# A change to a kernel

A Trainium2 kernel in raw Bass. Each change is traced through the code before it is run; then its result is given, and at the end why.

## The inputs

From the reference program:

~~~python
D_MODEL = 1024
BATCH = 1
SEQ = 512
DEPTH = 2
N_EVEN = (DEPTH + 1) // 2
N_ODD = DEPTH // 2
ALPHA = (2 * DEPTH) ** 0.25
BETA = (8 * DEPTH) ** -0.25
LN_EPS = 1e-5
SC_WIDTH = D_MODEL
SC_KERNEL = 3
SSM_INNER = D_MODEL
SSM_HEADDIM = 64
SSM_HEADS = SSM_INNER // SSM_HEADDIM
SSM_GROUPS = 2
SSM_STATE = 128
SSM_CONV = 4
SSM_CHUNK = 128
SSM_XBC = SSM_INNER + 2 * SSM_GROUPS * SSM_STATE
MIX0_IN = 3 * SC_WIDTH + SSM_INNER + SSM_XBC + SSM_HEADS
MIX0_OUT = SC_WIDTH + SSM_INNER
FOX_HEADS = 16
FOX_HEADDIM = D_MODEL // FOX_HEADS
FOX_WIDTH = FOX_HEADS * FOX_HEADDIM
FOX_IN = 3 * FOX_WIDTH + FOX_HEADS
FOX_BLOCK = 128
D_FF = 2816
FFN_KERNEL = 3
DEPTH_2 = 1
HEAD_DIM = 64
DIFF_HEADS = 8
DIFF_VDIM = 2 * HEAD_DIM
NSA_HEADS = 16
NSA_GROUPS = 4
NSA_HPG = NSA_HEADS // NSA_GROUPS
CMP_BLOCK = 32
CMP_STRIDE = 16
CMP_HIDDEN = 256
SEL_BLOCK = 64
SEL_TOP = 16
WINDOW = 512
FORCED_SCORE = 1e4
D_FF_2 = 4 * D_MODEL
ROPE_THETA = 10000.0
EPS = 1e-6
Q_BLOCK = 128
def setup_inputs(seed=0):
    out = dict(first_inputs(seed))
    for name, value in second_inputs(seed + 1).items():
        if name != "x":
            out[name + "_2"] = value
    return out
def setup_inputs(seed=0):
    import zlib
    import numpy as np
    out = dict(_drawn_inputs(seed))
    spreads = {}
    factors = {'ssm_conv_b': 5.913,
     'ssm_d': 2.97,
     'ssm_norm_g': 8.0,
     'ffn_conv_b': 8.0,
     'ln_mix_g_2': 3.545,
     'diff_q_norm_g_2': 6.493,
     'diff_k_norm_g_2': 6.451,
     'diff_lambda_q1_2': 7.604,
     'diff_lambda_k1_2': 6.443,
     'diff_lambda_q2_2': 3.028,
     'diff_subln_g_2': 7.355,
     'nsa_q_norm_g_2': 8.0,
     'nsa_k_norm_g_2': 8.0,
     'cmp_pos_k_2': 8.0,
     'cmp_pos_v_2': 3.751,
     'ln_mlp_g_2': 3.297}
    for name, (base, spread) in spreads.items():
        noise = np.random.default_rng([zlib.crc32(name.encode()), seed]).standard_normal(out[name].shape)
        drawn = base * np.exp(spread * noise) if base else spread * noise
        out[name] = __import__('jax').numpy.asarray(drawn.astype(out[name].dtype))
    for name, factor in factors.items():
        out[name] = (out[name] * factor).astype(out[name].dtype)
    return out
~~~

## The kernel

This version passes the check below. Parts that the changes do not touch are left out, as marked.

~~~python
import math
from collections import namedtuple
from contextlib import ExitStack
import numpy as np
import concourse.bass as bass
from concourse import mybir
F32, F32R, BF16 = mybir.dt.float32, mybir.dt.float32r, mybir.dt.bfloat16
ALU = mybir.AluOpType
ACT = mybir.ActivationFunctionType
AX = mybir.AxisListType.X
P = 128
SEQ, DM = 512, 1024
NC_ = SEQ // P
KT = DM // P
# ... lines 15 to 17 left out
HEADS, HD = 16, 64
# ... lines 19 to 21 left out
FT = DFF // P
# ... lines 23 to 26 left out
NSA_G = 4
HPG = HEADS // NSA_G
MASKED = -1e30
LAMBDA_INIT = 0.8 - 0.6 * math.exp(0.0)
ds = bass.ds
def build(nc, A, out):
# ... lines 33 to 43 left out
    def sems(prefix, names):
        return namedtuple(prefix, names)(*[sem(f"{prefix}_{n}") for n in names.split()])
# ... lines 46 to 57 left out
    X = place("X", [P, KT, SEQ])
    XH = place("XH", [P, KT, SEQ], F32R)
    XL = place("XL", [P, KT, SEQ], F32R)
    IDF = place("IDF", [P, P])
    ONES = place("ONES", [P, P])
    IDB = place("IDB", [P, P], BF16)
    MROW = place("MROW", [P, P], BF16)
    MCOL = place("MCOL", [P, P], BF16)
    PCOL = place("PCOL", [P, 608])
# ... lines 67 to 70 left out
    TINY = place("TINY", [P, 512])
    EPS = place("EPS", [P, 2])
    NM = place("NM", [P, 16])
    RS = place("RS", [P, 16])
    RW = place("RW", [P, 16])
# ... lines 76 to 79 left out
    GT = place("GT", [P, NC_, 48])
# ... lines 81 to 84 left out
    def a_(name, kb, shape, dt=F32):
        size = int(np.prod(shape[1:])) * (2 if dt == BF16 else 4)
        assert arena + kb * 1024 + size <= nc.sbuf_usable_end, (name, (nc.sbuf_usable_end - arena) / 1024)
        return place(name, shape, dt, at=arena + int(kb * 1024))
    PS = ctx.enter_context(nc.psum_tensor("PS", [P, 8, 512], F32))
    C_SC, C_SSM, C_SSMB, C_NG, C_MG2, C_ML2, C_SUB = 0, 24, 72, 84, 92, 100, 108
    C_LMG, C_LMB, C_LFG, C_LFB = 128, 144, 160, 176
    C_FW, C_FB = 256, 520
# ... lines 93 to 102 left out
    def lo(dve, b, U, i, u):
# ... lines 104 to 106 left out
    def mm3(pe, o, wh, wl, ah, al, first, last, rhs_is_weight=False):
# ... lines 108 to 125 left out
    def unit_tm(pe, b, U, i, u, banks, k0, before=None, tile_ready=None):
# ... lines 127 to 139 left out
    def flat(ap):
        return ap.rearrange("p a b -> p (a b)")
# ... lines 142 to 188 left out
    for name, U, bodies, _ in STREAM:
# ... lines 190 to 198 left out
    def loop(e, name, body, peel=0, peel_last=False):
        U, n = size[name]
        cut = n - 1 if (name == final or peel_last) else n
        for i in range(peel):
            body(i)
        if cut > peel:
            with e.Fori(peel, cut) as i:
                body(i)
        if cut < n and cut >= peel:
            body(n - 1)
    stage_end = sem("stage_end")
    passed = {}
    def barrier(e, key, wait=True):
# ... lines 212 to 394 left out
    def xbc_act(act):
        act.drain().then_inc(xb.copied, 4)
        act.drain().then_inc(xb.free, 4)
        def body(i):
            for u in range(5):
                if u < 4:
                    hi(act, first["xbc"], 4, i, u)
                    act.wait_ge(xb.conv, 4 * i + u + 1)
                    act.activation(XP[:, u, 3:3 + SEQ], PS[:, u, :], ACT.Copy).then_inc(xb.copied, 1)
# ... lines 404 to 450 left out
    def ln_act(act, s, g, b, split=True):
        square_act(act, s)
        act.wait_ge(s.ssq, s.at.ssq + KT)
        act.activation(LT[:, 3, :], PS[:, 1, :], ACT.Sqrt, bias=EPS[:, 0:1], scale=1.0 / DM).then_inc(s.std, 1)
# ... lines 455 to 460 left out
    def ln_dve(dve, s, g, b, split=True):
# ... lines 462 to 467 left out
        for m in range(KT):
            dve.tensor_tensor(X[:, m, :], X[:, m, :], LT[:, 2, :], ALU.subtract).then_inc(s.cent, 1)
# ... lines 470 to 476 left out
        for m in range(KT):
# ... lines 478 to 483 left out
            dve.tensor_tensor(XL[:, m, :], X[:, m, :], XH[:, m, :], ALU.subtract).then_inc(s.xl, 1)
    def rms_act(act, s, g):
        square_act(act, s)
        act.wait_ge(s.ssq, s.at.ssq + KT)
        act.activation(LT[:, 3, :], PS[:, 1, :], ACT.Sqrt, bias=EPS[:, 1:2], scale=1.0 / DM).then_inc(s.std, 1)
# ... lines 489 to 492 left out
    def rms_dve(dve, s, g, residual):
# ... lines 494 to 504 left out
        for m in range(KT):
# ... lines 506 to 509 left out
            dve.scalar_tensor_tensor(out=XL[:, m, :], in0=LT[:, (5, 6, 0, 1)[m % 4], :], scalar=PCOL[:, g + m:g + m + 1],
                                     in1=XH[:, m, :], op0=ALU.mult, op1=ALU.subtract).then_inc(s.xl, 1)
# ... lines 512 to 529 left out
        loop(pe, name, body, peel=1, peel_last=True)
# ... lines 531 to 550 left out
        loop(pe, name, body, peel=1)
    def ffn_up_act(act, l, s):
# ... lines 553 to 556 left out
        def body(i):
            for u in range(4):
                ring_step(hi, act, name, i, u)
                act.wait_ge(s.conv, s.at.conv + 4 * i + u + 1)
                act.activation(UP[:, u, 2:2 + SEQ], PS[:, u, :], ACT.Copy).then_inc(s.copied, 1)
                if u % 2:
# ... lines 563 to 566 left out
                    act.activation(FH[:, ds(2 * i + jj, 1), :], FY[:, jj:jj + 1, :], ACT.Copy).then_inc(s.hi, 1)
        loop(act, name, body)
    def ffn_up_dve(dve, l, s):
# ... lines 570 to 572 left out
        def body(i):
            for u in range(4):
# ... lines 575 to 577 left out
                col = C_FW + l * 132 + (u % 2) * FT + j
                dve.wait_ge(s.copied, s.at.copied + 4 * i + u + 5)
                tap = [PCOL[:, ds(col + 44 * t, 1)] for t in range(3)]
                bias = PCOL[:, ds(C_FB + l * 44 + (u % 2) * FT + j, 1)]
# ... lines 582 to 623 left out
    nr = [turn(nar, fm=1, copied=1) for _ in range(3)]
# ... lines 625 to 637 left out
    sd = sems("sd", "tr ev dt e w ln dta t1 scan t2 tot acs exps cb xdec st h yo ydone")
    V_, E_, W_, R_, Q_, LN_, DTA, DTV = t64
    DEC = a_("DEC", 63, [P, 4, 64])
    def ssd_pe(pe):
        narrow_pe(pe, nr[0], 4, SW[0], 0, 16, ACST).then_inc(sd.dt, 1)
# ... lines 643 to 647 left out
        for j in range(10):
# ... lines 649 to 653 left out
            last.then_inc(sd.tr, 1)
# ... lines 655 to 681 left out
    def ssd_act(act):
# ... lines 683 to 685 left out
        act.activation(E_, E_, ACT.Exp, scale=-1.0)
# ... lines 687 to 693 left out
        last.then_inc(sd.exps, 1)
    def ssd_dve(dve):
# ... lines 696 to 718 left out
        for j in range(10):
            dve.wait_ge(sd.tr, j + 1)
# ... lines 721 to 737 left out
        dve.wait_ge(sd.exps, 1)
# ... lines 739 to 769 left out
    sh = sems("sh", "sel bc e m y yd")
    def ssdh_pe(pe):
        with pe.Fori(0, GROUPS) as g:
            for i in range(4):
                n = 8 * g + 2 * i
                for hh in range(2):
                    pe.wait_ge(sh.sel, n + hh + 1)
                    pe.wait_ge(sh.e, n + hh + 1)
# ... lines 778 to 785 left out
                for hh in range(2):
                    pe.wait_ge(sh.m, n + hh + 1)
                    pe.wait_ge(sh.yd, n + hh + 1)
# ... lines 789 to 792 left out
    def ssdh_act(act):
        act.drain().then_inc(sh.e, 2)
        act.drain().then_inc(zs.left, 4)
        with act.Fori(0, GROUPS) as g:
            for i in range(4):
                n = 8 * g + 2 * i
                for hh in range(2):
                    act.wait_ge(sh.bc, n + hh + 1)
                    act.wait_ge(sh.yd, n + hh + 1)
                    for c in range(NC_):
                        last = act.activation(EM[:, hh, c * P:(c + 1) * P], PS[:, hh, c * P:(c + 1) * P], ACT.Exp,
                                              bias=DEC[:, 3, ds(c * 16 + n + hh, 1)])
# ... lines 805 to 809 left out
    def ssdh_dve(dve):
        dve.drain().then_inc(sh.yd, 2)
        with dve.Fori(0, GROUPS) as g:
            for i in range(4):
                n = 8 * g + 2 * i
                for hh in range(2):
                    dve.tensor_copy(SELB[:, hh, :],
                                    IDF[0:16, ds(n + hh, 1)].to_broadcast([HEADS, P])).then_inc(sh.sel, 1)
                for hh in range(2):
                    dve.wait_ge(sh.e, n + hh + 3)
# ... lines 820 to 822 left out
                for hh in range(2):
                    dve.wait_ge(sh.y, n + hh + 1)
# ... lines 825 to 838 left out
    def tm_copies(act, name, s, dst, q):
        act.wait_ge(unit_done, first[name] + 4 * q + 4)
        for c in range(NC_):
            act.activation(dst[:, c, 512 * q:512 * q + 512], PS[:, 4 * (q % 2) + c, :], ACT.Copy).then_inc(s.left, 1)
# ... lines 843 to 851 left out
    gn = sems("gn", "u ss std n tr hi lo")
    def gnorm_pe(pe):
        for f in range(KT):
            pe.wait_ge(gn.n, f // 4 + 1)
            if f >= 4:
                pe.wait_ge(gn.lo, f - 3)
            for c in range(NC_):
                last = pe.transpose(PS[:, f % 4, c * P:(c + 1) * P], YB[:, c, f * P:(f + 1) * P], IDF[:, :])
            last.then_inc(gn.tr, 1)
    def gnorm_act(act):
        for g in range(GROUPS):
            for c in range(NC_):
                act.wait_ge(gn.u, g * NC_ + c + 1)
                act.activation(XS[:, c, g * 512:(g + 1) * 512], YB[:, c, g * 512:(g + 1) * 512], ACT.Square,
                               accum_out=TINY[:, g * NC_ + c:g * NC_ + c + 1])
        act.drain()
        act.activation(TINY[:, 8:16], TINY[:, 0:8], ACT.Sqrt, bias=EPS[:, 0:1], scale=1.0 / 512).then_inc(gn.std, 1)
        for f in range(KT):
            act.wait_ge(gn.tr, f + 1)
            act.activation(YH[:, 8 + f, :], PS[:, f % 4, :], ACT.Copy,
                           scale=PCOL[:, C_NG + f:C_NG + f + 1]).then_inc(gn.hi, 1)
    def gnorm_dve(dve):
# ... lines 874 to 885 left out
        for f in range(KT):
            dve.wait_ge(gn.hi, f + 1)
            dve.scalar_tensor_tensor(out=YL[:, 8 + f, :], in0=PS[:, f % 4, :], scalar=PCOL[:, C_NG + f:C_NG + f + 1],
                                     in1=YH[:, 8 + f, :], op0=ALU.mult, op1=ALU.subtract).then_inc(gn.lo, 1)
    def foxqk_pe(pe):
        name, s = "foxqk", fq
        def body(i):
# ... lines 893 to 896 left out
            if at_start(i, 0):
                narrow_pe(pe, nr[1], 4, SW[0], 16, 32, NCUM).then_inc(fg.f, 1)
        loop(pe, name, body, peel=1)
    attn_s = shared("attn", "qz sc mx ex cb tr pt pv ov")
    NP = 4
    LAG = 3
    def attn_turn(loops, n, slots):
        m = loops * n
        return turn(attn_s, qz=loops, sc=m, mx=m, ex=m + slots, tr=m, pt=m, pv=m + 2, ov=m // NC_ + 2)
    def scores_pe(pe, bank, q, k, qb):
        n = (qb + 1) * P
        pe.matmul(PS[:, bank, 0:n], q, k(n), start=True, stop=False)
        return pe.matmul(PS[:, bank, qb * P:n], IDB[:, :], MROW[:, :], start=False, stop=True)
    def attn_pe(pe, s, loops, n, slots, scores, pblock, PTx, value, ready, width):
        pe.drain().then_inc(s.pv, 2)
        with pe.Fori(0, loops) as i:
            B = i * n
            pe.wait_ge(s.qz, s.at.qz + i + 1)
            for t in range(n + LAG + 1):
                if t < n:
                    if slots <= LAG:
                        pe.wait_ge(s.ex, s.at.ex + B + t + 1)
                    scores(i, t).then_inc(s.sc, 1)
                if LAG <= t < n + LAG:
                    k = t - LAG
                    pe.wait_ge(ready[0], ready[1] + B + k)
                    for b in range(k % 4 + 1):
                        last = pe.transpose(PS[:, 4 + k % 2, b * P:(b + 1) * P], pblock(k, b), IDF[:, :])
                    last.then_inc(s.tr, 1)
                if t > LAG:
                    k = t - LAG - 1
                    pe.wait_ge(s.pt, s.at.pt + B + k + 1)
                    if k % NC_ == 0:
                        pe.wait_ge(s.ov, s.at.ov + (n // NC_) * i + k // NC_ + 1)
                    o = slice((k % NC_) * width, (k % NC_ + 1) * width)
                    for b in range(k % 4 + 1):
                        last = pe.matmul(PS[:, 6 + k // NC_ % 2, o], PTx[:, k % 2, b * P:(b + 1) * P], value(i, k, b),
                                         start=b == 0, stop=b == k % 4)
                    last.then_inc(s.pv, 1)
    def attn_act(act, s, loops, n, slots, queries, exps, PTx):
        act.drain().then_inc(s.ex, slots)
        with act.Fori(0, loops) as i:
            B = i * n
            queries(i).then_inc(s.qz, 1)
            for t in range(n + LAG):
                if t >= LAG:
                    k = t - LAG
                    act.wait_ge(s.tr, s.at.tr + B + k + 1)
                    act.wait_ge(s.pv, s.at.pv + B + k + 1)
                    w = (k % 4 + 1) * P
                    act.activation(PTx[:, k % 2, 0:w], PS[:, 4 + k % 2, 0:w], ACT.Copy).then_inc(s.pt, 1)
                if t < n:
                    act.wait_ge(s.mx, s.at.mx + B + t + 1)
                    exps(t).then_inc(s.ex, 1)
    def attn_dve(dve, s, loops, n, maxima, output, combine=None):
        dve.drain().then_inc(s.ov, 2)
        with dve.Fori(0, loops) as i:
            B = i * n
            for t in range(n + LAG + 2):
                if t < n:
                    dve.wait_ge(s.sc, s.at.sc + B + t + 1)
                    maxima(t).then_inc(s.mx, 1)
                if combine is not None and 1 <= t <= n:
                    combine(B, t - 1).then_inc(s.cb, 1)
                k = t - LAG - 2
                if k >= 0 and k % NC_ == NC_ - 1:
                    dve.wait_ge(s.pv, s.at.pv + B + k + 3)
                    output(i, k // NC_).then_inc(s.ov, 1)
    def one_softmax(act, dve, PBx):
        def exps(t):
            w = (t % 4 + 1) * P
            return act.activation(PBx(t, 0, w), PS[:, t % 4, 0:w], ACT.Exp, bias=NM[:, t % 4:t % 4 + 1],
                                  accum_out=RS[:, t % 16:t % 16 + 1])
        def maxima(t):
# ... lines 971 to 976 stand in the diff
    QT = a_("QT", 64, [P, KT, SEQ])
    QZ = a_("QZ", 80, [P, 4, SEQ])
    PB = a_("PB", 88, [P, NP, SEQ])
    PT = a_("PT", 96, [P, 2, SEQ])
    NCUM = a_("NCUM", 100, [HEADS, SEQ])
    ONE16 = a_("ONE16", 102, [HEADS, SEQ])
    fq = turn(left_s, left=2 + 16)
    fv = turn(left_s, left=8)
    fg = sems("fg", "f w ln sp t1 cum row")
    fa = attn_turn(4, 16, 4)
# ... lines 987 to 1002 left out
    def foxqk_stage_act(act):
# ... lines 1004 to 1007 left out
        act.activation(E_, E_, ACT.Exp, scale=-1.0).then_inc(fg.ln, 1)
# ... lines 1009 to 1052 left out
    def head_queries(act, QZx, src, i):
        for h in range(4):
            last = act.activation(QZx[0:HD, h:h + 1, :], src[(h % 2) * HD:(h % 2 + 1) * HD, ds(2 * i + h // 2, 1), :],
                                  ACT.Copy)
        return last
    def fox_act(act):
        exps, _ = one_softmax(act, None, lambda t, a, b: PB[:, t % NP, a:b])
        attn_act(act, fa, 4, 16, 4, lambda i: head_queries(act, QZ, QT, i), exps, PT)
    def fox_dve(dve):
        def output(i, h):
            rw = RW[:, 4 * (h % 2):4 * (h % 2) + 4]
            dve.reciprocal(rw, RS[:, 4 * (h % 4):4 * (h % 4) + 4])
            dve.drain()
            return dve.tensor_tensor(OB[:, :, ds(i * 256 + h * HD, HD)],
                                     PS[:, 6 + h % 2, 0:256].rearrange("p (c d) -> p c d", c=NC_),
                                     rw.unsqueeze(2).to_broadcast([P, NC_, HD]), ALU.mult)
        _, maxima = one_softmax(None, dve, None)
        attn_dve(dve, fa, 4, 16, maxima, output)
    split_s = shared("split", "tr hi lo")
    def split_fm(src, dh, dl, gain=None, const=1.0):
        s = turn(split_s, tr=KT, hi=KT, lo=KT)
        def f_pe(pe):
            for f in range(KT):
                if f >= 4:
                    pe.wait_ge(s.lo, s.at.lo + f - 3)
                for c in range(NC_):
                    last = pe.transpose(PS[:, f % 4, c * P:(c + 1) * P], src[:, c, f * P:(f + 1) * P], IDF[:, :])
                last.then_inc(s.tr, 1)
        def f_act(act):
            for f in range(KT):
                act.wait_ge(s.tr, s.at.tr + f + 1)
                act.activation(dh[:, f, :], PS[:, f % 4, :], ACT.Copy,
                               scale=const if gain is None else gain).then_inc(s.hi, 1)
        def f_dve(dve):
            for f in range(KT):
                dve.wait_ge(s.hi, s.at.hi + f + 1)
                dve.scalar_tensor_tensor(out=dl[:, f, :], in0=PS[:, f % 4, :],
                                         scalar=const if gain is None else gain,
                                         in1=dh[:, f, :], op0=ALU.mult, op1=ALU.subtract).then_inc(s.lo, 1)
        return f_pe, f_act, f_dve, None
# ... lines 1093 to 1115 left out
    def head_ss_chunk(dve, t, ss, TMP):
        _, nh, w = t.shape
# ... lines 1118 to 1122 left out
    def heads_of(T, c0=0, c1=DM):
# ... lines 1124 to 1128 left out
    def rope_stage(items, TABC, TMP, tabs_at, load=False):
        s = turn(rope_s, tab=len(items), ss=1, rt=1)
        at = [0]
# ... lines 1132 to 1143 left out
        def f_dve(dve):
# ... lines 1145 to 1152 left out
            for k, (T, nh, RAB, _) in enumerate(items):
                for c in range(NC_):
                    rope_chunk(dve, T(c), T(c), nh, RAB, c, TINY[:, at[k] + c * nh:at[k] + (c + 1) * nh], TMP)
        return None, f_act, f_dve, f_pool
    fm_s = shared("fm", "tr ev")
    def to_fm(items, act_too=None, dve_too=None, pool_too=None):
        s = turn(fm_s, tr=len(items), ev=len(items))
        def f_pe(pe):
            for k, (src, _, _) in enumerate(items):
                if k >= 4:
                    pe.wait_ge(s.ev, s.at.ev + k - 3)
                for c in range(NC_):
                    last = pe.transpose(PS[:, k % 4, c * P:(c + 1) * P], src(c), IDF[:, :])
                last.then_inc(s.tr, 1)
        def f_act(act):
            for k, (_, dst, scale) in enumerate(items):
# ... lines 1169 to 1175 stand in the diff
            if act_too is not None:
                act_too(act)
        return f_pe, f_act, dve_too, pool_too
    def per(ap, n):
        return ap.rearrange("p (h d) -> p h d", h=n)
    TQ = a_("TQ", 0, [P, NC_, DM])
    TK = a_("TK", 16, [P, NC_, DM])
    DV = a_("DV", 32, [P, NC_, DM])
    DQF = a_("DQF", 48, [P, KT, SEQ])
    DKF = a_("DKF", 64, [P, KT, SEQ])
    OD = a_("OD", 16, [P, NC_, DM])
# ... lines 1187 to 1189 left out
    TMPD = a_("TMPD", 86, [P, DM])
# ... lines 1191 to 1196 left out
    dl = sems("dl", "a b")
# ... lines 1198 to 1210 left out
    def lam_act(act):
        act.wait_ge(dl.a, 1)
        act.activation(LAM[:, 3:5], LAM[:, 1:3], ACT.Exp).then_inc(dl.b, 1)
# ... lines 1214 to 1230 left out
    def diff_act(act):
        def exps(t):
            w = (t % 4 + 1) * P
            for hh in range(2):
                r, q = 2 * (t % 2) + hh, 2 * (t % NP) + hh
                last = act.activation(PBD[:, q, 0:w], PS[:, r, 0:w], ACT.Exp, bias=NM[:, r:r + 1],
                                      accum_out=RS[:, q:q + 1])
            return last
        attn_act(act, da, 4, 8, 2, lambda i: diff_queries(act, i), exps, PTD)
    def diff_dve(dve):
        def maxima(t):
# ... lines 1242 to 1245 left out
        def combine(B, t):
            w, q = (t % 4 + 1) * P, 2 * (t % NP)
            dve.wait_ge(da.ex, da.at.ex + B + t + 3)
# ... lines 1249 to 1255 left out
        def output(i, h):
            return dve.tensor_copy(OD[:, :, ds(i * 256 + h * P, P)],
                                   PS[:, 6 + h % 2, :].rearrange("p (c d) -> p c d", c=NC_))
        attn_dve(dve, da, 4, 8, maxima, output, combine)
    sl = sems("sl", "ss rt")
    TMPS = a_("TMPS", 32, [P, DM])
    def subln_act(act, step):
        if step == NC_:
            act.wait_ge(sl.ss, 1)
            act.activation(TINY[:, 64:96], TINY[:, 0:32], ACT.Sqrt, bias=EPS[:, 1:2], scale=1.0 / P).then_inc(sl.rt, 1)
    def subln_dve(dve, step):
# ... lines 1267 to 1272 left out
            return
        if step == NC_:
            dve.wait_ge(sl.rt, 1)
            dve.reciprocal(TINY[:, 0:32], TINY[:, 64:96])
            dve.drain()
            dve.tensor_scalar(TINY[:, 0:32], TINY[:, 0:32], 1.0 - LAMBDA_INIT, None, ALU.mult)
            dve.drain()
        c = step - NC_
        dve.tensor_tensor(head(c), head(c), TINY[:, c * 8:(c + 1) * 8].unsqueeze(2).to_broadcast([P, 8, P]),
# ... lines 1282 to 1292 stand in the diff
    RH = a_("RH", 80, [P, 16, P])
    HV = a_("HV", 40, [P, 2, NSA_G, 4, 32])
    VBD = a_("VBD", 84, [P, NSA_G, 4 * HD])
    CKT = a_("CKT", 72, [P, 4, 2, HD])
    cm = sems("cm", "w tr kc2 rh hid gel out ss rt kn kt pos")
    def cmp_dma(act):
        for n, (w1, w2_, pos) in enumerate((("cmp_k_w1_2", "cmp_k_w2_2", "cmp_pos_k_2"),
                                            ("cmp_v_w1_2", "cmp_v_w2_2", "cmp_pos_v_2"))):
            act.dma_start(CW[n][:, :, :], A[w1][0].rearrange("(k p) c -> p k c", p=P)).then_inc(cm.w, 16)
# ... lines 1302 to 1305 left out
    def cmp_pe(pe):
        pe.wait_ge(cm.w, 16 * 7)
        pe.transpose(PS[:, 5, 0:32], CPROW[:, :], IDF[0:32, 0:32]).then_inc(cm.pos, 1)
        for n in range(2):
# ... lines 1310 to 1313 left out
            last.then_inc(cm.tr, 1)
# ... lines 1315 to 1328 left out
        pe.transpose(PS[:, 6, 0:P], CKT[:, 3, :, :].rearrange("p a d -> p (a d)"), IDF[:, :]).then_inc(cm.kt, 1)
# ... lines 1330 to 1335 left out
    def cmp_act(act):
        for n in range(2):
            act.wait_ge(cm.tr, n + 1)
# ... lines 1339 to 1348 left out
        act.activation(LAM[:, 5:6], LAM[:, 6:7], ACT.Sqrt, bias=EPS[:, 1:2], scale=1.0 / HD).then_inc(cm.rt, 1)
# ... lines 1350 to 1356 left out
    def cmp_dve(dve):
# ... lines 1358 to 1375 left out
        dve.tensor_reduce(LAM[:, 6:7], CKT[:, 0, 1, :], AX, ALU.add).then_inc(cm.ss, 1)
# ... lines 1377 to 1389 left out
            dve.tensor_tensor(CKT[:, 3, a, :], CKT[:, 1, 0, :], CKT[:, 1, 1, :], ALU.add)
        dve.drain().then_inc(cm.kn, 1)
        dve.wait_ge(cm.hid, 2)
        dve.memset(VBD[:, :, :], 0.0)
        dve.drain()
        dve.wait_ge(cm.out, 2)
        for a in range(4):
            rows_ = slice(32 * a, 32 * a + 32)
            dve.tensor_copy(VBD[rows_, :, a * HD:(a + 1) * HD], per(PS[rows_, 7, 0:256], NSA_G))
# ... lines 1399 to 1407 stand in the diff
        for g in range(NSA_G):
            for r in range(2):
                half = slice(r * HD, (r + 1) * HD)
                for k in range(2 * NC_):
                    qb, j = divmod(k, 2)
# ... lines 1413 to 1435 stand in the diff
        act.drain().then_inc(ca.sig, 1)
        for g in range(NSA_G):
            act.wait_ge(ca.m, g + 1)
# ... lines 1439 to 1447 stand in the diff
        pool.wait_ge(ca.mask, 1)
        pool.affine_select(out=CMASK[:, :, :], in_=CMASK[:, :, :], compare_op=ALU.is_ge, fill=MASKED,
                           base=-(CMP_BLOCK - 1), pattern=[[P, NC_], [-CMP_STRIDE, 32]], channel_multiplier=1)
        pool.drain().then_inc(ca.mask, 1)
    def cattn_dve(dve):
        n = NC_ * HPG
        narrow_dve(dve, nr[2], 6, 48, GFM)
        dve.wait_ge(ca.mask, 2)
        dve.wait_ge(ca.sig, 1)
        def over(ap, k):
            return ap.unsqueeze(2).to_broadcast([P, k, 32])
        for g in range(NSA_G):
            sc, mx = SC[g], TINY[:, n * g:n * (g + 1)]
            dve.wait_ge(ca.sc, g + 1)
            for r in range(2):
                dve.tensor_tensor(sc.rearrange("p (a b two) k -> p a b two k", a=NC_, two=2)[:, :, :, r, :],
# ... lines 1464 to 1470 left out
            dve.tensor_tensor(sc, sc, over(mx, n), ALU.subtract)
            dve.drain().then_inc(ca.m, 1)
        dve.wait_ge(ca.ex, NSA_G)
        total, inv, scale = (TINY[:, k * NCH:(k + 1) * NCH] for k in (1, 2, 3))
        for g in range(NSA_G):
            dve.tensor_reduce(total[:, n * g:n * (g + 1)], SC[g], AX, ALU.add)
        dve.drain()
        dve.tensor_scalar(total, total, 1e-30, None, ALU.max)
        dve.drain()
        dve.reciprocal(inv, total)
        dve.drain()
        for g in range(NSA_G):
            dve.tensor_tensor(scale[:, n * g:n * (g + 1)].rearrange("p (a b) -> p a b", a=NC_),
                              inv[:, n * g:n * (g + 1)].rearrange("p (a b) -> p a b", a=NC_),
                              GT[:, :, 12 * g:12 * g + 10:3], ALU.mult)
        dve.drain()
# ... lines 1487 to 1537 stand in the diff
    def merge_pe(pe):
        def body(i):
            for u in range(8):
                jj = u // 4
# ... lines 1542 to 1549 stand in the diff
                jj = u // 4
                ring_step(hi, act, "merge", i, u)
                if u % 4 >= 2:
                    act.wait_ge(mg.free, 2 * i + jj + 1)
                    act.wait_ge(unit_done, first["merge"] + 8 * i + u + 1)
                    act.activation(SG[:, 2 * jj + u % 4 - 2, :], PS[:, u, :], ACT.Sigmoid).then_inc(mg.sig, 1)
                if u % 4 == 3:
                    act.wait_ge(mg.y, 2 * i + jj + 1)
                    act.activation(MXH[:, ds(2 * i + jj, 1), :], MT[:, 2 * jj:2 * jj + 1, :],
                                   ACT.Copy).then_inc(mg.hi, 1)
        loop(act, "merge", body)
    def merge_dve(dve):
        dve.drain().then_inc(mg.free, 2)
        def body(i):
            for u in range(8):
# ... lines 1565 to 1568 left out
                dve.wait_ge(mg.sig, 2 * (2 * i + jj) + 2)
                dve.wait_ge(unit_done, first["merge"] + 8 * i + u + 1)
# ... lines 1571 to 1584 left out
    def mlp_up(name, s, add=None, after=None):
# ... lines 1586 to 1595 left out
        def f_act(act):
            act.drain().then_inc(s.relu, 2)
            def body(i):
                for u in range(2):
# ... lines 1600 to 1604 left out
                    act.activation(MH[:, ds(2 * i + u, 1), :], RL[:, 2 + u:3 + u, :], ACT.Copy).then_inc(s.hi, 1)
# ... lines 1606 to 1621 left out
    def add_banks(dve, done):
        for m in range(KT):
            dve.tensor_tensor(X[:, m, :], X[:, m, :], PS[:, m, :], ALU.add).then_inc(done, 1)
# ... lines 1625 to 1627 left out
    fin = sems("fin", "half add tr out st")
    OT = a_("OT", 0, [P, NC_, DM])
    r0, r1 = (turn(norm_s, cent=KT, sq=KT, ssq=KT, std=1, tmp=KT, hi=KT, xl=KT) for n in range(2))
    def tm_stage(name, s, dst, loads=None, rope=None, after=None, behind=None, beside=None):
# ... lines 1632 to 1644 left out
        T, nh, RAB, gain, TABC, tabs_at, TMP = rope
# ... lines 1646 to 1650 left out
        def f_act(act):
            if loads is not None:
                loads(act)
            for p in range(U * bodies):
# ... lines 1655 to 1657 left out
                if p % 2 == 0 and c < NC_:
                    act.wait_ge(r.ss, r.at.ss + c + 1)
                    act.activation(TINY[:, 256 + c * nh:256 + (c + 1) * nh], TINY[:, c * nh:(c + 1) * nh], ACT.Sqrt,
                                   bias=EPS[:, 1:2], scale=1.0 / HD).then_inc(r.rt, 1)
# ... lines 1662 to 1681 left out
    def finish_pe(pe):
        for f in range(KT):
# ... lines 1684 to 1688 left out
            last.then_inc(fin.tr, 1)
    def finish_dve(dve):
        add_banks(dve, fin.add)
        for f in range(KT):
            dve.wait_ge(fin.tr, f + 1)
            dve.tensor_copy(OT[:, :, f * P:(f + 1) * P],
                            PS[:, f % 4, :].rearrange("p (c t) -> p c t", c=NC_)).then_inc(fin.out, 1)
    def stages(e, kind):
        fns = STAGES[kind]
        for k, fn in enumerate(fns):
            if fn is not None:
                fn(e)
            barrier(e, kind, wait=not (kind == "pe" and plan[k][-1] == AHEAD))
    AHEAD = "ahead"
    plan = [
# ... lines 1704 to 1733 left out
        (lambda e: ssq_pe(e, r0), lambda e: rms_act(e, r0, C_MG2), lambda e: rms_dve(e, r0, C_MG2, False), None, AHEAD),
        tm_stage("dq", dq, TQ, after=r0, loads=lambda act: load_table(act, TABD)) + (AHEAD,),
        tm_stage("dk", dk, TK, rope=(heads_of(TQ), 16, RABQ, "dq", TABD, 16, TMPD), behind="tm") + (AHEAD,),
        tm_stage("dv", dvs, DV, rope=(heads_of(TK), 16, RABK, "dk", TABD, 16, TMPD), behind="tm"),
        to_fm([(lambda c, f=f: TQ[:, c, f * P:(f + 1) * P], DQF[:, f, :], SCALE) for f in range(KT)]
              + [(lambda c, f=f: TK[:, c, f * P:(f + 1) * P], DKF[:, f, :], 1.0) for f in range(KT)],
              lam_act, lam_dve, zero_halves),
        (diff_pe, diff_act, diff_dve, None),
        tm_stage("nq", nq, TQ, loads=lambda act: (load_table(act, TABN), cmp_dma(act)),
                 beside=(subln_act, subln_dve)),
        split_fm(OD, YDH, YDL, gain=PCOL[:, C_SUB:C_SUB + 1]),
        tm_stage("nkv", nkv, T3, rope=(heads_of(TQ), 16, RABN, "nq", TABN, 32, TMPN)),
        (cmp_pe, cmp_act, cmp_dve, None),
        rope_stage([(heads_of(T3, 512, 768), 4, RABKS, "ks"), (heads_of(T3, 1024, 1280), 4, RABKW, "kw")],
# ... lines 1748 to 1758 stand in the diff
        (lambda e: ssq_pe(e, r1), lambda e: rms_act(e, r1, C_ML2), lambda e: rms_dve(e, r1, C_ML2, True), None, AHEAD),
        mlp_up("mupa", ua, after=r1) + (AHEAD,),
        (lambda e: kmajor_pe(e, "mdna", MH, ML, (ua.relu, ua.at.relu + 2 + 16)), lambda e: split_only(hi, e, "mdna"),
         lambda e: split_only(lo, e, "mdna"), None),
        mlp_up("mupb", ub, add=fin.half) + (AHEAD,),
        (lambda e: kmajor_pe(e, "mdnb", MH, ML, (ub.relu, ub.at.relu + 2 + 16)), lambda e: split_only(hi, e, "mdnb"),
         lambda e: split_only(lo, e, "mdnb"), None),
    ]
    plan.append((finish_pe, None, finish_dve, None))
    STAGES = {k: [p[j] for p in plan] for j, k in enumerate(("pe", "act", "dve", "pool"))}
    block = ctx.enter_context(nc.Block())
    @block.sync
    def _(sp):
# ... lines 1772 to 1791 left out
    def _(pool):
        stages(pool, "pool")
    @block.scalar
    def _(act):
# ... lines 1796 to 1798 left out
    def _(dve):
        stages(dve, "dve")
    @block.tensor
    def _(pe):
        stages(pe, "pe")
    ctx.close()
def constants():
    half = HD // 2
    inv = np.float32(10000.0) ** (-np.arange(half, dtype=np.float32) / np.float32(half))
# ... lines 1808 to 1820 left out
    for name, value in {**inputs, **constants()}.items():
# ... lines 1822 to 1828 left out
~~~

## The check

Each version is built for the chip and then run in the instruction-level simulator with its race detector on. The run must end, and the outputs must be finite and agree with the reference within bounds. A version can fail by a data race, a semaphore race, a deadlock, NaN or inf, wrong values, a read of memory that it has not written, or a refusal by the build. The simulator fills memory that was never written with NaN and refuses most reads of bytes that still belong to an earlier tile.

## Change 1, to the kernel above

~~~diff
--- before.py
+++ after.py
@@ -971,6 +971,167 @@
             w = (t % 4 + 1) * P
             return dve.tensor_reduce(NM[:, t % 4:t % 4 + 1], PS[:, t % 4, 0:w], AX, ALU.max, negate=True)
         return exps, maxima
+    SUBS = (((3, 0),), ((2, 0), (0, 384)), ((1, 0),))
+    POFF = (0, 128, 384, 768)
+    NMCOL = {3: 0, 0: 2, 2: 4, 1: 6}
+    CHUNKS = (((0, 0, 0),), ((0, 1, 0), (0, 3, 384)), ((1, 0, 0),), ((1, 1, 0), (1, 3, 384)),
+              ((0, 2, 0), (1, 2, 256)))
+    PTAT = {0: (0, 0), 1: (1, 0), 3: (1, 384)}
+    def pt_of(PTx, hh, b):
+        n = SEQ - b * P
+        if b == 2:
+            return PTx[:, 4, 256 * hh:256 * hh + n]
+        chunk, at = PTAT[b]
+        return PTx[:, 2 * hh + chunk, at:at + n]
+    def pair_sems(prefix):
+        return sems(prefix, "qk sc mx ex rw nr tr pa pd pv oa od")
+    def pair_scores_pe(pe, s, t, sub, query, key, bias=None):
+        i = 3 * t + sub
+        if i >= 2:
+            pe.wait_ge(s.ex, i - 1)
+        banks = [2 * (i % 2) + hh for hh in range(2)]
+        for hh in range(2):
+            for k, (qb, c0) in enumerate(SUBS[sub]):
+                d = c0 + qb * P
+                pe.matmul(PS[:, banks[hh], d:d + P], IDB[:, :], MROW[:, :], start=k == 0, stop=False,
+                          skip_group_check=True)
+        for qb, c0 in SUBS[sub]:
+            n = (qb + 1) * P
+            if bias is not None:
+                for hh in range(2):
+                    pe.matmul(PS[:, banks[hh], c0:c0 + n], *bias(t, hh, n), start=False, stop=False,
+                              skip_group_check=True)
+            for hh in range(2):
+                last = pe.matmul(PS[:, banks[hh], c0:c0 + n], query(t, hh, qb), key(t, hh, n), start=False,
+                                 stop=True, skip_group_check=True)
+        last.then_inc(s.sc, 1)
+    def pair_turn_pe(pe, s, t, chunk, Px):
+        j = 5 * t + chunk
+        if chunk == 0:
+            pe.wait_ge(s.nr, 3 * t + 3)
+        if j >= 2:
+            before = chunk - 2 if chunk >= 2 else chunk + 3
+            done = t if chunk >= 2 else t - 1
+            if before in (0, 2):
+                pe.wait_ge(s.pa, 2 * done + before // 2 + 1)
+            else:
+                pe.wait_ge(s.pd, 3 * done + {1: 1, 3: 2, 4: 3}[before])
+        for hh, b, at in CHUNKS[chunk]:
+            for qb in range(b, NC_):
+                c = at + (qb - b) * P
+                last = pe.transpose(PS[:, 4 + j % 2, c:c + P], Px[:, t % 2, hh, POFF[qb] + b * P:POFF[qb] + (b + 1) * P],
+                                    IDF[:, :])
+        last.then_inc(s.tr, 1)
+    def pair_values_pe(pe, s, t, o, opens, PTx, value):
+        pe.wait_ge(s.pa, 2 * t + 2)
+        pe.wait_ge(s.pd, 3 * t + 3)
+        for b in range(NC_):
+            for hh in range(2):
+                last = pe.matmul(PS[64 * hh:64 * hh + 64, 6 + o % 2, b * P:SEQ], value(t, hh, b), pt_of(PTx, hh, b),
+                                 start=opens and b == 0, stop=b == NC_ - 1, skip_group_check=True)
+        last.then_inc(s.pv, 1)
+    def pair_pe(pe, s, n, Px, PTx, query, key, value, bias=None, first_values=None, per_out=1):
+        for t in range(n + 2):
+            if t < n:
+                pe.wait_ge(s.qk, t // per_out + 1)
+                pair_scores_pe(pe, s, t, 0, query, key, bias)
+            if t >= 2:
+                k = t - 2
+                o = k // per_out
+                if k % per_out == 0 and o >= 2:
+                    pe.wait_ge(s.od, o - 1)
+                if k % per_out == 0 and first_values is not None:
+                    first_values(pe, o)
+                pair_values_pe(pe, s, k, o, k % per_out == 0 and first_values is None, PTx, value)
+            if t < n:
+                pair_scores_pe(pe, s, t, 1, query, key, bias)
+            if 1 <= t <= n:
+                for chunk in range(3):
+                    pair_turn_pe(pe, s, t - 1, chunk, Px)
+            if t < n:
+                pair_scores_pe(pe, s, t, 2, query, key, bias)
+            if 1 <= t <= n:
+                for chunk in range(3, 5):
+                    pair_turn_pe(pe, s, t - 1, chunk, Px)
+    def pair_exps_act(act, s, t, sub, Px):
+        i = 3 * t + sub
+        act.wait_ge(s.mx, i + 1)
+        if sub == 0 and t >= 2:
+            act.wait_ge(s.tr, 5 * (t - 2) + 5)
+        for qb, c0 in SUBS[sub]:
+            n = (qb + 1) * P
+            for hh in range(2):
+                col = 8 * (t % 2) + NMCOL[qb] + hh
+                last = act.activation(Px[:, t % 2, hh, POFF[qb]:POFF[qb] + n], PS[:, 2 * (i % 2) + hh, c0:c0 + n],
+                                      ACT.Exp, bias=NM[:, col:col + 1], accum_out=RS[:, col:col + 1])
+        last.then_inc(s.ex, 1)
+    def pair_copy(e, s, t, chunk, PTx):
+        e.wait_ge(s.tr, 5 * t + chunk + 1)
+        if t:
+            e.wait_ge(s.pv, t)
+        return PTx[:, chunk, :], PS[:, 4 + (5 * t + chunk) % 2, :]
+    def pair_act(act, s, n, Px, PTx, output, per_out=1):
+        for t in range(n + 2):
+            if t < n:
+                pair_exps_act(act, s, t, 0, Px)
+                pair_exps_act(act, s, t, 1, Px)
+            if t >= 2 and (t - 2) % per_out == per_out - 1:
+                act.wait_ge(s.pv, t - 1)
+                output((t - 2) // per_out).then_inc(s.oa, 1)
+            if 1 <= t <= n:
+                for chunk in (0, 2):
+                    act.activation(*pair_copy(act, s, t - 1, chunk, PTx), ACT.Copy).then_inc(s.pa, 1)
+            if t < n:
+                pair_exps_act(act, s, t, 2, Px)
+    def pair_maxima_dve(dve, s, t, sub):
+        i = 3 * t + sub
+        dve.wait_ge(s.sc, i + 1)
+        for qb, c0 in SUBS[sub]:
+            n = (qb + 1) * P
+            for hh in range(2):
+                col = 8 * (t % 2) + NMCOL[qb] + hh
+                last = dve.tensor_reduce(NM[:, col:col + 1], PS[:, 2 * (i % 2) + hh, c0:c0 + n], AX, ALU.max, negate=True)
+        last.then_inc(s.mx, 1)
+    def pair_weights_dve(dve, s, t, sub):
+        i = 3 * t + sub
+        dve.wait_ge(s.ex, i + 1)
+        if t >= 2:
+            dve.wait_ge(s.nr, i - 5)
+        c0, w = ((0, 2), (2, 4), (6, 2))[sub]
+        c0 += 8 * (t % 2)
+        dve.reciprocal(RW[:, c0:c0 + w], RS[:, c0:c0 + w]).then_inc(s.rw, 1)
+    def pair_dve(dve, s, n, PTx, output, per_out=1):
+        for t in range(n + 2):
+            if t < n:
+                pair_maxima_dve(dve, s, t, 0)
+            if 1 <= t <= n:
+                pair_weights_dve(dve, s, t - 1, 2)
+            if t < n:
+                pair_maxima_dve(dve, s, t, 1)
+                pair_weights_dve(dve, s, t, 0)
+            if t >= 2 and (t - 2) % per_out == per_out - 1:
+                o = (t - 2) // per_out
+                dve.wait_ge(s.oa, o + 1)
+                output(o).then_inc(s.od, 1)
+            if 1 <= t <= n:
+                dve.tensor_copy(*pair_copy(dve, s, t - 1, 1, PTx)).then_inc(s.pd, 1)
+            if t < n:
+                pair_maxima_dve(dve, s, t, 2)
+                pair_weights_dve(dve, s, t, 1)
+            if 1 <= t <= n:
+                for chunk in (3, 4):
+                    dve.tensor_copy(*pair_copy(dve, s, t - 1, chunk, PTx)).then_inc(s.pd, 1)
+    def pair_pool(pool, s, n, Px, gate=None):
+        for t in range(n):
+            for sub in range(3):
+                pool.wait_ge(s.rw, 3 * t + sub + 1)
+                for qb, _ in SUBS[sub]:
+                    for hh in range(2):
+                        col = 8 * (t % 2) + NMCOL[qb] + hh
+                        p = Px[:, t % 2, hh, POFF[qb]:POFF[qb] + (qb + 1) * P]
+                        pool.tensor_scalar(p, p, RW[:, col:col + 1], 1.0 if gate is None else gate(t, hh, qb),
+                                           ALU.mult, ALU.mult)
+                pool.drain().then_inc(s.nr, 1)
     KZ = a_("KZ", 0, [P, HEADS, SEQ])
     VT = a_("VT", 32, [P, NC_, DM])
     OB = a_("OB", 48, [P, NC_, DM])
@@ -1169,7 +1330,8 @@
                 act.wait_ge(s.tr, s.at.tr + k + 1)
                 if isinstance(dst, tuple):
                     for h, d in enumerate(dst):
-                        last = act.activation(d[0:HD, :], PS[h * HD:(h + 1) * HD, k % 4, :], ACT.Copy)
+                        for to in range(2):
+                            last = act.activation(d[to * HD:(to + 1) * HD, :], PS[h * HD:(h + 1) * HD, k % 4, :], ACT.Copy)
                     last.then_inc(s.ev, 1)
                 else:
                     act.activation(dst, PS[:, k % 4, :], ACT.Copy, scale=scale).then_inc(s.ev, 1)
@@ -1282,11 +1444,11 @@
                           ALU.mult)
     T3 = a_("T3", 16, [P, NC_, 6 * NSA_G * HD])
     QF = a_("QF", 40, [P, KT, SEQ])
-    KF = [a_("KSF", 56, [P, NSA_G, SEQ]), a_("KWF", 64, [P, NSA_G, SEQ])]
+    KD = [a_("KSD", 56, [P, NSA_G, SEQ]), a_("KWD", 64, [P, NSA_G, SEQ])]
+    VN = [a_("VSN", 80, [P, NC_, NSA_G * HD]), a_("VWN", 0, [P, NC_, NSA_G * HD])]
     TABN, RABN, TMPN = a_("TABN", 72, [P, NC_, 2, HD]), a_("RABN", 74, [P, NC_, 2, HD]), a_("TMPN", 76, [P, DM])
     TABKN, TMPK = a_("TABKN", 64, [P, NC_, 2, HD]), a_("TMPK", 60, [P, DM])
     RABKS, RABKW = a_("RABKS", 56, [P, NC_, 2, HD]), a_("RABKW", 58, [P, NC_, 2, HD])
-    ON = a_("ON", 0, [P, NC_, DM])
     nq, nkv = turn(left_s, left=8), turn(left_s, left=12)
     CW = [a_("CWK", 40, [P, 16, CMP_HIDDEN]), a_("CWV", 56, [P, 16, CMP_HIDDEN])]
     KC2 = a_("KC2", 72, [P, NSA_G, SEQ])
@@ -1399,9 +1561,9 @@
     NCH = NSA_G * NC_ * HPG
     SC = [T3[:, g, 0:512].rearrange("p (n k) -> p n k", k=32) for g in range(NSA_G)]
     CMASK = T3[:, 0, 512:512 + P].rearrange("p (c n) -> p c n", c=NC_)
-    PTC = a_("PTC", 72, [P, 2, SEQ])
+    PTC = a_("PTC", 72, [P, NSA_G, SEQ])
     GFM = PTC[:, 0, :]
-    ca = sems("ca", "gate sig mask sc m ex p tr pt o od")
+    ca = sems("ca", "gate sig mask sc m ex p tr pt")
     def cattn_pe(pe):
         narrow_pe(pe, nr[2], 6, SW[1], 0, 48, GFM).then_inc(ca.gate, 1)
         pe.wait_ge(ca.sig, 1)
@@ -1413,23 +1575,13 @@
                     last = pe.matmul(PS[:, g + 4 * r, k * 32:(k + 1) * 32],
                                      QF[half, 2 * g + j, qb * P:(qb + 1) * P], KCF[half, g, :], start=True, stop=True)
             last.then_inc(ca.sc, 1)
-        for g in range(NSA_G + 1):
-            if g < NSA_G:
-                pe.wait_ge(ca.p, g + 1)
-                if g >= 2:
-                    pe.wait_ge(ca.pt, g - 1)
-                for qb in range(NC_):
-                    last = pe.transpose(PS[:, g % 2, qb * P:(qb + 1) * P], T3[:, g, qb * P:(qb + 1) * P], IDF[:, :])
-                last.then_inc(ca.tr, 1)
-            if g:
-                q = g - 1
-                pe.wait_ge(ca.pt, q + 1)
-                if q >= 2:
-                    pe.wait_ge(ca.od, q - 1)
-                for qb in range(NC_):
-                    last = pe.matmul(PS[:, 2 + 2 * (q % 2) + qb // 2, (qb % 2) * 256:(qb % 2) * 256 + 256],
-                                     PTC[:, q % 2, qb * P:(qb + 1) * P], VBD[:, q, :], start=True, stop=True)
-                last.then_inc(ca.o, 1)
+        for g in range(NSA_G):
+            pe.wait_ge(ca.p, g + 1)
+            if g >= 2:
+                pe.wait_ge(ca.pt, g - 1)
+            for qb in range(NC_):
+                last = pe.transpose(PS[:, g % 2, qb * P:(qb + 1) * P], T3[:, g, qb * P:(qb + 1) * P], IDF[:, :])
+            last.then_inc(ca.tr, 1)
     def cattn_act(act):
         act.wait_ge(ca.gate, 1)
         act.activation(GT[:, :, :], PS[:, 7, 0:192].rearrange("p (c k) -> p c k", c=NC_), ACT.Sigmoid)
@@ -1439,9 +1591,7 @@
             act.activation(SC[g], SC[g], ACT.Exp).then_inc(ca.ex, 1)
         for g in range(NSA_G):
             act.wait_ge(ca.tr, g + 1)
-            if g >= 2:
-                act.wait_ge(ca.o, g - 1)
-            act.activation(PTC[:, g % 2, :], PS[:, g % 2, :], ACT.Copy).then_inc(ca.pt, 1)
+            act.activation(PTC[:, g, :], PS[:, g % 2, :], ACT.Copy).then_inc(ca.pt, 1)
     def cattn_pool(pool):
         pool.memset(CMASK[:, :, :], 0.0)
         pool.drain().then_inc(ca.mask, 1)
@@ -1487,51 +1637,46 @@
         for g in range(NSA_G):
             dve.tensor_tensor(SC[g], SC[g], over(scale[:, n * g:n * (g + 1)], n), ALU.mult)
             dve.drain().then_inc(ca.p, 1)
-        for g in range(NSA_G):
-            dve.wait_ge(ca.o, g + 1)
-            for b in range(2):
-                dve.tensor_copy(ON[:, 2 * b:2 * b + 2, g * 256:(g + 1) * 256],
-                                PS[:, 2 + 2 * (g % 2) + b, :].rearrange("p (a k) -> p a k", a=2))
-            dve.drain().then_inc(ca.od, 1)
-    QZN = a_("QZN", 76, [P, HPG, SEQ])
-    PTN = a_("PTN", 72, [P, 2, SEQ])
-    OTMP = a_("OTMP", 84, [P, NC_, HD])
-    NSTEP = HPG * 2 * NC_
-    na = attn_turn(NSA_G, NSTEP, 4)
-    def pn(t, a, b):
-        return T3[:, t % NP, a:b]
-    def zero_rows(pool):
-        for T in (KF[0], KF[1], QZN):
-            pool.memset(T[HD:P, :, :], 0.0)
+    PN = a_("PN", 16, [P, 2, 2, 1280])
+    PTN = a_("PTN", 4, [P, 5, SEQ])
+    NPAIR = HEADS // 2
+    na = pair_sems("na")
+    def values_pool(pool):
+        for b in range(2):
+            pool.tensor_copy(VN[b][:, :, :], T3[:, :, 768 + 512 * b:1024 + 512 * b])
     def nsa_pe(pe):
-        attn_pe(pe, na, NSA_G, NSTEP, 4,
-                lambda g, t: scores_pe(pe, t % 4, QZN[:, t // 8, (t % 4) * P:(t % 4 + 1) * P],
-                                       lambda n: flat(KF[t // 4 % 2][:, ds(g, 1), 0:n]), t % 4),
-                lambda k, b: pn(k, b * P, (b + 1) * P), PTN,
-                lambda g, k, b: T3[:, b, ds(768 + 512 * (k // 4 % 2) + HD * g, HD)], (na.ex, na.at.ex + 4 + 1), HD)
+        def query(t, hh, qb):
+            return QF[HD * hh:HD * hh + HD, t // 2, qb * P:(qb + 1) * P]
+        def key(t, hh, n):
+            return KD[t % 2][HD * hh:HD * hh + HD, t // 4, 0:n]
+        def value(t, hh, b):
+            return VN[t % 2][:, b, HD * (t // 4):HD * (t // 4 + 1)]
+        def compressed(pe, o):
+            pe.matmul(PS[:, 6 + o % 2, :], VBD[:, o // 2, (o % 2) * P:(o % 2 + 1) * P], PTC[:, o // 2, :],
+                      start=True, stop=False, skip_group_check=True)
+        pair_pe(pe, na, 2 * NPAIR, PN, PTN, query, key, value, None, compressed, 2)
     def nsa_act(act):
-        exps, _ = one_softmax(act, None, pn)
-        attn_act(act, na, NSA_G, NSTEP, 4, lambda g: head_queries(act, QZN, QF, g), exps, PTN)
+        act.drain().then_inc(na.qk, NPAIR)
+        pair_act(act, na, 2 * NPAIR, PN, PTN, lambda o: act.activation(QF[:, o, :], PS[:, 6 + o % 2, :], ACT.Copy), 2)
     def nsa_dve(dve):
-        def output(g, q):
-            hh, branch = q // 2, q % 2
-            inv, rw = (RW[:, 8 * (q % 2) + r:8 * (q % 2) + r + 4] for r in (0, 4))
-            dve.reciprocal(inv, RS[:, 4 * (q % 4):4 * (q % 4) + 4])
-            dve.drain()
-            dve.tensor_tensor(rw.unsqueeze(2), inv.unsqueeze(2),
-                              GT[:, :, ds(12 * g + 3 * hh + 1 + branch, 1)], ALU.mult)
-            dve.drain()
-            dve.tensor_tensor(OTMP[:, :, :], PS[:, 6 + q % 2, 0:256].rearrange("p (c d) -> p c d", c=NC_),
-                              rw.unsqueeze(2).to_broadcast([P, NC_, HD]), ALU.mult)
-            dve.drain()
-            o = ON[:, :, ds(g * 256 + hh * HD, HD)]
-            return dve.tensor_tensor(o, o, OTMP[:, :, :], ALU.add)
-        _, maxima = one_softmax(None, dve, None)
-        attn_dve(dve, na, NSA_G, NSTEP, maxima, output)
+        pair_dve(dve, na, 2 * NPAIR, PTN, lambda o: dve.drain(), 2)
+    def nsa_pool(pool):
+        def gate(t, hh, qb):
+            col = 3 * (2 * (t // 2) + hh) + 1 + t % 2
+            return GT[:, qb, col:col + 1]
+        pair_pool(pool, na, 2 * NPAIR, PN, gate)
+    ny = sems("ny", "hi lo")
+    def ysplit_act(act):
+        for j in range(KT):
+            act.activation(YNH[:, j, :], QF[:, j, :], ACT.Copy).then_inc(ny.hi, 1)
+    def ysplit_dve(dve):
+        for j in range(KT):
+            dve.wait_ge(ny.hi, j + 1)
+            dve.tensor_tensor(YNL[:, j, :], QF[:, j, :], YNH[:, j, :], ALU.subtract).then_inc(ny.lo, 1)
     YNH = a_("YNH", 16, [P, KT, SEQ], F32R)
-    YNL = a_("YNL", 32, [P, KT, SEQ], F32R)
-    MXH = a_("MXH", 48, [P, KT, SEQ], F32R)
-    MXL = a_("MXL", 64, [P, KT, SEQ], F32R)
+    YNL = a_("YNL", 56, [P, KT, SEQ], F32R)
+    MXH = a_("MXH", 32, [P, KT, SEQ], F32R)
+    MXL = a_("MXL", 72, [P, KT, SEQ], F32R)
     SG = a_("SG", 0, [P, 4, SEQ])
     MT = a_("MT", 8, [P, 4, SEQ])
     mg = sems("mg", "sig y hi free")
@@ -1542,8 +1687,10 @@
                 if u % 4 == 0:
                     pe.wait_ge(mg.free, 2 * i + jj + 1)
                 ah, al = ((YDH, YDL), (YNH, YNL), (XH, XL), (XH, XL))[u % 4]
+                if isinstance(i, int) and u == 1:
+                    pe.wait_ge(ny.lo, KT)
                 unit_fm(pe, first["merge"], 8, i, u, PS[:, u, :], ah, al)
-        loop(pe, "merge", body)
+        loop(pe, "merge", body, peel=1)
     def merge_act(act):
         def body(i):
             for u in range(8):
@@ -1748,11 +1895,11 @@
                    TABKN, TMPK, 48, load=True),
         to_fm([(lambda c, f=f: TQ[:, c, f * P:(f + 1) * P], QF[:, f, :], SCALE) for f in range(KT)]
               + [(lambda c, b=b, j=j: T3[:, c, 512 + 512 * b + j * P:512 + 512 * b + (j + 1) * P],
-                  (KF[b][:, 2 * j, :], KF[b][:, 2 * j + 1, :]), 1.0) for b in range(2) for j in range(2)],
-              pool_too=zero_rows),
+                  (KD[b][:, 2 * j, :], KD[b][:, 2 * j + 1, :]), 1.0) for b in range(2) for j in range(2)],
+              pool_too=values_pool),
         (cattn_pe, cattn_act, cattn_dve, cattn_pool),
-        (nsa_pe, nsa_act, nsa_dve, None),
-        split_fm(ON, YNH, YNL),
+        (nsa_pe, nsa_act, nsa_dve, nsa_pool),
+        (None, ysplit_act, ysplit_dve, None, AHEAD),
         (merge_pe, merge_act, merge_dve, None),
         (lambda e: kmajor_pe(e, "out2", MXH, MXL), lambda e: split_only(hi, e, "out2"),
          lambda e: split_only(lo, e, "out2"), None),
~~~

### Trace

1. The diff, hunk by hunk.
 - New pair attention helpers (`SUBS`, `POFF`, `pair_pe`, `pair_act`, `pair_dve`, `pair_pool`): PS banks 0-3 for scores, 4-5 for transposes, 6-7 for outputs, columns 0-15 of NM, RS and RW, and twelve semaphores.
 - `to_fm`: a tuple destination is written to both partition halves.
 - Layout: `KF` becomes `KD`; `VN` is new at 80 and 0; `ON` is gone.
 - `PTC` grows to four slots; `ca.o` and `ca.od` go.
 - `cattn_pe`, `cattn_act` and `cattn_dve`: the compressed value matmuls and copies are removed.
 - The nsa stage is rewritten, with `PN` at 16, `PTN` at 4, `values_pool` and `nsa_pool`; `ysplit` replaces `split_fm`.
 - `YNL`, `MXH` and `MXL` move; `merge_pe` gets a wait and a peel.
 - The plan: `pool_too=values_pool`, `nsa_pool`, and ysplit with AHEAD.

2. Byte map in KiB of the arena.
 - `T3` is 4*1536*4 = 24, at 16-40. `QF` is 40-56.
 - `KD` is 56-64 and 64-72. `PTC` is 4*512*4 = 8, at 72-80.
 - `VN[0]` is 4*256*4 = 4, at 80-84. `VBD` is 4*256*4 = 4, at 84-88.
 - `VN[1]` is 0-4. `PTN` is 5*512*4 = 10, at 4-14. `PN` is 2*2*1280*4 = 20, at 16-36.
 - `MXL` ends at 88, which `VBD` already reached, so no sum grows past the old one.
 - `TQ = a_("TQ", 0, [P, NC_, DM])` is 4*1024*4 = 16, at 0-16.

3. Score and exp order. Does PE overwrite a score bank before exp has read it? Step i uses banks 2*(i%2)+hh and waits `s.ex >= i-1`, which means exps 0..i-2 are done; i=2 waits for 1. On the middle trip i=24 (t=8, sub 0), the wait is 23, so step 22 is finished. Max reads come before exp through `s.mx`. Only k=0 in a bank has start=True; the later matmuls accumulate or overwrite by the bits. The two heads use separate banks, so two row tiles never share one. This closes.

4. Statistics columns. NM, RS and RW columns repeat every two t. `exps` with sub 0 and t>=2 waits `s.tr >= 5*(t-2)+5`; those transposes waited `s.nr >= 3*(t-2)+3`, and nr follows rw, so RS and Px are free. `pair_weights_dve` waits `s.nr >= i-5` before it rewrites RW: for t=2, sub 0, i=6, nr>=1, which covers step 0. This is consistent.

5. Transpose and copy counts. Chunk j uses bank 4+j%2 and must follow the copy of j-2. For t=1, chunk 0: `before`=3, done=0, so pd>=2, and chunk 3 is the second DVE copy. For t=1, chunk 1: before=4, pd>=3. For t=1, chunk 2: before=0, done=1, pa>=3, the first ACT copy of t=1. PTx slots are reused after `s.pv >= t`, meaning values 0..t-1. The last value step is t=15, in trip 17. Nothing is short.

6. Deadlock question. In trip t, PE does scores 0, values t-2, scores 1, turns 0-2 of t-1, scores 2, turns 3-4. Turn 0 needs nr = 3(t-1)+3, hence `pair_weights_dve(t-1, 2)`, which DVE issues just after `pair_maxima_dve(t, 0)`. That needs only scores 0 of t, already issued. ACT's output waits pv>=t-1, issued before scores 1. DVE's wait on `s.oa` depends on exps already enabled. `od` is first needed at o=2 as 1, supplied in trip 3 and needed in trip 6. No cycle appears.

7. The value path. `compressed` opens bank 6+o%2 with start=True over 128 partitions and 512 columns; the pairs then accumulate with start=False, `opens` being False. `PTC` keeps all four groups, and the removed `ca.o` waits guarded only the two-slot reuse. Pair o uses `VBD[:, o//2, (o%2)*P:...]`, heads 2o and 2o+1. `nsa_act` writes `QF[:, o, :]` after `pv >= t-1`; PE runs the scores of 2o and 2o+1 before those values, and TensorE matmuls complete in program order by the Trainium skill's page "TensorE: Matmul & The Clock Gate". The overwrite is ordered.

8. Who writes `VN` before nsa reads it? `values_pool`, run as `pool_too` in the `to_fm` stage: `pool.tensor_copy(VN[b][:, :, :], T3[:, :, 768 + 512 * b:1024 + 512 * b])` for b = 0, 1. Its sources are the value columns 768-1023 and 1280-1535, which the rope stage does not rotate (512:768 and 1024:1280) and which this stage only reads. For b=0 the destination is 80-84, inside the old `QZN` (76-84), which `zero_rows` cleared in this same stage. Both points are fine.

9. For b=1 the destination is 0-4 KiB on every partition. What else touches those bytes in this stage? The first eight items are `lambda c, f=f: TQ[:, c, f * P:(f + 1) * P]`, and `f_pe` does `pe.transpose(PS[:, k % 4, c * P:(c + 1) * P], src(c), IDF[:, :])`. With c=0, TQ[:, 0, 0:1024] is exactly bytes 0-4095, the whole of `VN[1]`. For k=0, c=0 PE reads bytes 0-511; for k=7, c=0 it reads 3584-4095.

10. Is there an order between them? `values_pool` contains no wait. `f_pe` waits only `s.ev` for k>=4, an ACT semaphore, so PE does not wait for Pool or Pool for PE. `return f_pe, f_act, dve_too, pool_too` passes the pool function on unwrapped, and `stages` calls each engine's function at once after the previous barrier. The barrier at the end of this stage comes after both. The old `zero_rows` wrote only the upper halves of `KF` and `QZN`, outside 0-16, and `ON` at 0 was written only in later stages, so the old stage had no such overlap. The engines are independent processors that synchronize only through semaphores, as the Trainium skill's architecture page says. The Pool write of `VN[1]` and the PE reads of `TQ` chunk 0 are therefore unordered.

11. Remaining places. The `KD` copies write partitions 0-63 and 64-127 from both halves of PS on ACT, with one increment on the last of the four; `TABKN`, `RABKS` and `TMPK` below them belong to the earlier rope stage. `MXH` at 32-48 overlaps `QF` at 40-56, which `ysplit_dve` reads; `merge_pe` waits `ny.lo >= KT` before unit 1, and the `MXH` write needs `mg.y`, which comes later. `pair_pool` touches SBUF only, as Pool must.

12. Weighing. The pair loops' counts hold. The unordered write into `TQ` chunk 0 exists on every schedule and comes before cattn and nsa. Late PE reads could also pick up values in place of queries, giving wrong numbers, but the race detector meets the overlap first. The forecast is a data race in the `to_fm` stage between Pool's copy into `VN[1]` and PE's transposes of `TQ`.

Verdict before the run: it fails with a data race (chance of passing: 4 in 100).

### Result

The version failed with a data race.

~~~text
RaceCondition: Single-core race (core 0)
WRITE(VWN_143) without proper synchronization with prior op READ(TQ_122) which is PE instruction #7803, but this WRITE is only synchronized with PE instructions through #7802.
Prior Instruction I-12002 :  PE Matmult wait:S[stage_end]>=124 out=[dt.float32@PS_set:[[4096, 128], [1, 128]]] in=[dt.float32@IDF_55_set:[[128, 128], [1, 128]], dt.float32@TQ_122_set:[[4096, 128], [1, 128]]] start_tensor_calc=True stop_tensor_calc=True is_transpose=True tile_size=(128, 128) tile_position=(0, 0) 
Current Instruction I-1151 :  PL TensorCopy out=[dt.float32@VWN_143_set:[[1024, 128], [1, 1024]]] in=[dt.float32@T3_138_set+1280:[[6144, 128], [1536, 4], [1, 256]]] 
~~~

## Trying a fix

Steps 9 and 10 found it. Current I-1151 is Pool's copy for b=1 writing `VWN_143`; prior I-12002 is a PE transpose reading `TQ_122`, PE instruction #7803. Pool is synchronized only through #7802. The b=1 copy has to follow a barrier after the `TQ` reads.

~~~diff
--- before.py
+++ after.py
@@ -1594,4 +1594,5 @@
             act.activation(PTC[:, g, :], PS[:, g % 2, :], ACT.Copy).then_inc(ca.pt, 1)
     def cattn_pool(pool):
+        pool.tensor_copy(VN[1][:, :, :], T3[:, :, 1280:1536])
         pool.memset(CMASK[:, :, :], 0.0)
         pool.drain().then_inc(ca.mask, 1)
@@ -1643,6 +1644,5 @@
     na = pair_sems("na")
     def values_pool(pool):
-        for b in range(2):
-            pool.tensor_copy(VN[b][:, :, :], T3[:, :, 768 + 512 * b:1024 + 512 * b])
+        pool.tensor_copy(VN[0][:, :, :], T3[:, :, 768:1024])
     def nsa_pe(pe):
         def query(t, hh, qb):
~~~

The barrier after `to_fm` now stands between the `TQ` transposes and the write of `VN[1]`, and the barrier after cattn precedes its use in nsa. In cattn, `SC` and `CMASK` end at column 640 of `T3`, so the source 1280-1535 stays intact, and no printed line there uses bytes 0-4 KiB. No count changes. The remaining risk is a fault in the new pair loops or merge overlap that this race hid. Chance of passing: 85 in 100.

The patched version passed the check.

The pass confirms that moving the `VN[1]` copy to `cattn_pool` removes the reported race; the patched version was not run on a chip. This cures the fault. The copy no longer overlaps `to_fm` and now precedes the mask work. The cause's "has to follow a barrier" is too strong: a wait in Pool on the `s.tr` count after item 7 would also order it. Both hunks ran together. The try also rests on lines left out: the body of `barrier`, the placement of `KCF`, and the left-out lines of the cattn stage, which could use bytes 0-4 KiB or the source columns. The pass shows no fault there.

## Why change 1 failed

The rule, from the code and the message: a write must be ordered after every earlier read of its bytes. Before the change nothing had to order Pool and PE here, because `zero_rows` stayed clear of `TQ`.

A chip would be exposed too: the Trainium skill's architecture page calls unsynchronized access to one memory a real hazard. Values could replace queries before PE reads them (not run).

The trace in hindsight. The forecast before the run of the change was right, and by the real cause. Steps 8 to 10 decided it, step 9 by the shared bytes and step 10 by the missing wait.

Step 7 is false in "the removed `ca.o` waits guarded only the two-slot reuse": `dve.wait_ge(ca.o, g + 1)` also guarded DVE's reads of banks 2-5 into `ON`. Those copies went with it, so nothing follows. Step 8 overstates `zero_rows`: it cleared only partitions 64-127 of `QZN`, as step 10 says. No printed code of that stage other than the copy touches 80-84, so nothing follows there either.

The pass of the patched version agrees with steps 3 to 7 on the pair loops' counts and the absence of deadlock in the simulator. Step 10 leans on `barrier`, whose body is left out; the PE wait on `stage_end` in the message supports it.

To carry over. When a copy into a newly placed buffer is hung on an existing stage as another engine's side job, compare its byte range with every buffer the other engines still read or write in that stage, and look for a wait or a barrier that orders the overlapping accesses.
